# A change to a kernel

A Trainium2 kernel in Tile. Each change is traced through the code before it is run; then its result is given, and at the end why.

## The inputs

From the reference program:

~~~python
D_MODEL = 1024
BATCH = 1
SEQ = 512
DEPTH = 2
ATT_HEADS = 8
ATT_HEAD_DIM = 64
ATT_WIDTH = ATT_HEADS * ATT_HEAD_DIM
DILATED_PATTERNS = ((128, 1), (512, 4), (2048, 16))
ATT_BLOCK = 128
ROPE_THETA = 500000.0
ROPE_DIM = ATT_HEAD_DIM // 4
MLSTM_HEADS = 4
MLSTM_HEAD_DIM = 128
MLSTM_WIDTH = MLSTM_HEADS * MLSTM_HEAD_DIM
MLSTM_CHUNK = 64
CONV_WIDTH = 4
FORGET_BIAS = 3.0
D_FF = 4 * D_MODEL
NORM_EPS = 1e-6
COL_AQ = 0
COL_AK = COL_AQ + ATT_WIDTH
COL_AV = COL_AK + ATT_WIDTH
COL_MQ = COL_AV + ATT_WIDTH
COL_MK = COL_MQ + MLSTM_WIDTH
COL_MV = COL_MK + MLSTM_WIDTH
COL_MO = COL_MV + MLSTM_WIDTH
COL_MI = COL_MO + MLSTM_WIDTH
COL_MF = COL_MI + MLSTM_HEADS
COL_GA = COL_MF + MLSTM_HEADS
COL_GB = COL_GA + D_MODEL
D_IN = COL_GB + D_MODEL
GRID_W = 64
CTX_LEN = 256
N_MIXERS = 4
Q_BLOCK = 128
ROPE_BASE = 10000.0
EPS = 1e-6
F32 = jnp.float32
MLA_HEADS = 16
MLA_Q_RANK = 384
MLA_KV_RANK = 256
MLA_NOPE = 64
MLA_ROPE = 32
MLA_V = 64
MLA_WIDTH = MLA_HEADS * MLA_V
def setup_inputs(seed=0):
    out = dict(first_inputs(seed))
    for name, value in second_inputs(seed + 1).items():
        if name != "x":
            out[name + "_2"] = value
    return out
def setup_inputs(seed=0):
    import zlib
    import numpy as np
    out = dict(_drawn_inputs(seed))
    spreads = {}
    factors = {'conv_b': 5.617,
     'mlstm_norm_w': 2.667,
     'ada_b_2': 2.739,
     'mla_q_norm_2': 8.0,
     'mla_w_uq_2': 3.212,
     'mla_kv_norm_2': 8.0,
     'gla_b_gf_2': 6.236,
     'gla_b_gb_2': 7.545,
     'gla_o_norm_2': 5.84}
    for name, (base, spread) in spreads.items():
        noise = np.random.default_rng([zlib.crc32(name.encode()), seed]).standard_normal(out[name].shape)
        drawn = base * np.exp(spread * noise) if base else spread * noise
        out[name] = __import__('jax').numpy.asarray(drawn.astype(out[name].dtype))
    for name, factor in factors.items():
        out[name] = (out[name] * factor).astype(out[name].dtype)
    return out
~~~

## The kernel

This version passes the check below. Parts that the changes do not touch are left out, as marked.

~~~python
import itertools
import math
from contextlib import ExitStack
import numpy as np
import concourse.bass as bass
import concourse.tile as tile
from concourse import mybir
F32 = mybir.dt.float32
F32R = mybir.dt.float32r
I32 = mybir.dt.int32
U32 = mybir.dt.uint32
AF = mybir.ActivationFunctionType
OP = mybir.AluOpType
# ... lines 14 to 25 left out
def _wide(w, k0, c0, n=512):
    return w[k0 * 128:(k0 + 2) * 128, c0:c0 + n].reshape(2, 128, n).transpose(1, 0, 2).reshape(128, 2 * n)
def _cols(v):
    return v.reshape(-1, 128).T
def pack_layer(a, l):
    w = a["w_in"][l]
    u = [_wide(w, k, c) for c in (C_AQ, C_AK, C_AV, C_MV) for k in (0, 2, 4, 6)]
    for h in range(4):
        u += [_tall(w, c + 128 * h) for c in (C_MQ, C_MK, C_MO)]
    pa, pb, wo = a["w_proj_att"][l], a["w_proj_mlstm"][l], a["w_out"][l]
    for kh in range(2):
        for j in range(4 * kh, 4 * kh + 4):
            u += [_tall(w, C_GA + 128 * j), _tall(w, C_GB + 128 * j),
                  np.concatenate([_tall(pa, 128 * j), _tall(pb, 128 * j)], axis=1)]
        for ch in range(2):
            u += [_wide(wo, 4 * kh + k, 512 * ch) for k in (0, 2)]
    f1, f2 = a["w_ff1"][l], a["w_ff2"][l]
    for b in range(9):
        if b < 8:
            u += [_tall(f1, 512 * b + 128 * j) for j in range(4)]
        if b:
            for ch in range(2):
                u += [_wide(f2, 4 * (b - 1) + k, 512 * ch) for k in (0, 2)]
# ... lines 49 to 56 left out
def pack_mla(a):
    w, uq, ukv, wo = (a[f"mla_{n}_2"][0] for n in ("w_in", "w_uq", "w_ukv", "w_out"))
    u = [_wide(w, 2 * k, 0, 384) for k in range(4)] + [_wide(w, 2 * k, 384, 288) for k in range(4)]
# ... lines 60 to 62 left out
    q = uq.reshape(384, 16, 96)
    swap = q[:, :, 64:96].reshape(384, 16, 2, 2, 8)[:, :, :, ::-1].reshape(384, 16, 32)
    q = np.concatenate([q, swap], axis=2).reshape(384, 2048)
    for p in range(8):
        if p % 4 == 0:
            u.append(np.concatenate([_tall(kn, 128 * (p + j)) for j in range(4)], axis=1))
# ... lines 69 to 75 stand in the diff
    k, q = ([_tall(w, c + 128 * h) for h in range(4)] for c in (512, 0))
    v, gate, o = ([[_wide(m, 2 * i, c + 512 * b) for i in range(4)] for b in range(2)]
                  for m, c in ((w, 1024), (w, 2048), (wo, 0)))
    u = [_tall(np.tile(w[:, 3072:3104], (1, 4)), 0)] + k + q[0:2] + v[0] + [q[2]] + v[1] + [q[3]]
    return _units(u + gate[0] + gate[1] + o[0] + o[1])
def _units(u):
    m = np.zeros((len(u), 128, 1024), np.float32)
    for i, x in enumerate(u):
# ... lines 84 to 90 left out
def constants():
    i = np.arange(128)
    c = {"ident": np.eye(128, dtype=np.float32)}
# ... lines 94 to 97 left out
    inv = np.float32(500000.0) ** (-np.arange(0, 16, 2, dtype=np.float32) / np.float32(16))
    n = np.arange(512, dtype=np.int32)
    iv = np.float32(10000.0) ** (-np.arange(8, dtype=np.float32) / np.float32(8))
# ... lines 101 to 106 left out
    c["spread"] = np.zeros((8, 2, 128), np.float32)
    for h in range(4):
        c["spread"][h, 0, 32 * h] = c["spread"][4 + h, 1, 32 * h] = 1.0
# ... lines 110 to 143 left out
class Prog:
    def __init__(self, tc, A, ctx):
        self.tc, self.nc, self.A, self.ctx = tc, tc.nc, A, ctx
        self.const = self.pool("const", 1)
        self.res = self.pool("res", 1)
        self.raw = self.pool("raw", 2)
        self.spl = self.pool("spl", 4)
        self.sm = self.pool("sm", 4)
        self.mhalf = self.const.tile([128, 4], F32, name="mhalf")
        self.nc.gpsimd.memset(self.mhalf, -0.5)
        self.zero = self.const.tile([128, 1], F32, name="zero")
        self.nc.gpsimd.memset(self.zero, 0.0)
        self.ident = self.load(self.const, "k_ident", [128, 128], "ident")
    def pool(self, name, bufs, stack=None, **kw):
        return (stack or self.ctx).enter_context(self.tc.tile_pool(name=name, bufs=bufs, reuse_waits="tile", **kw))
    def load(self, pool, key, shape, name, dtype=F32, ap=None, **kw):
        t = pool.tile(shape, dtype, name=name, **kw)
        self.nc.sync.dma_start(t, self.A[key] if ap is None else ap)
        return t
    def rows(self, pool, ap, n, name, **kw):
        t = pool.tile([128, n], F32, name=name, **kw)
        self.nc.sync.dma_start(t, bass.AP(tensor=ap.tensor, offset=ap.offset, ap=[[0, 128], [1, n]]))
        return t
    def psum(self, st, **banks):
        self.ps = {k: (self.pool("ps" + k, n, st, space=PSUM), 512 * b) for k, (n, b) in banks.items()}
    def bank(self, k):
# ... lines 170 to 181 left out
    def split(self, hi, lo, src, scale=None):
# ... lines 183 to 195 left out
            raw = self.raw.tile([128, 1024], F32, name="raw")
            self.nc.sync.dma_start(raw[:, 0:n], units[i][:, 0:n])
            w = self.spl.tile([128, 2, 1024], F32R, name="spl")
# ... lines 199 to 204 left out
        mm(ps, lh, rh, start=start, stop=False)
        mm(ps, lh, rl, start=False, stop=False)
        mm(ps, ll, rh, start=False, stop=stop)
# ... lines 208 to 215 left out
    def norm_T(self, xs, wbc, pool, tag, dst, t):
        nc = self.nc
        xn = pool.tile([128, 1024], F32, name="xn", tag=tag)
        ssq = self.sm.tile([128, 1], F32, name="ssq")
        nc.scalar.activation(xn, xs[t], AF.Square, accum_out=ssq)
        r = self.rstd(ssq, D)
        nc.vector.scalar_tensor_tensor(xn, xs[t], r, wbc, op0=OP.mult, op1=OP.mult)
        for g in range(2):
            ps = self.bankT()
            for k in range(4):
                nc.tensor.transpose(ps[:, k * 128:(k + 1) * 128], xn[:, (4 * g + k) * 128:(4 * g + k + 1) * 128], self.ident)
            self.split(dst[g][:, 0, :, t * 128:(t + 1) * 128], dst[g][:, 1, :, t * 128:(t + 1) * 128],
                       ps.rearrange("p (k n) -> p k n", k=4))
def rms(P, dst, x, row, junk):
    ssq = P.sm.tile([128, 1], F32, name="ssq")
    P.nc.scalar.activation(junk, x, AF.Square, accum_out=ssq)
    r = P.rstd(ssq, D)
    P.nc.vector.scalar_tensor_tensor(dst, x, r, row, op0=OP.mult, op1=OP.mult)
def act_of(tiles):
    return lambda k: (tiles[k // 4][:, 0, k % 4], tiles[k // 4][:, 1, k % 4])
def trig_tables(P, ck):
    nc = P.nc
    pos = P.load(ck, "pos", [128, 4], "pos", I32)
    inv = P.load(ck, "k_inv", [128, 8], "inv")
    posf = ck.tile([128, 4], F32, name="posf")
    nc.vector.tensor_copy(posf, pos)
    ang = ck.tile([128, 2, 4, 8], F32, name="ang")
# ... lines 243 to 245 left out
    p1, p2 = 6.28125, 0.0019340515136718750
    p3 = 2.0 * math.pi - p1 - p2
    rn = ck.tile([128, 2, 4, 8], F32, name="rn")
    magic = 12582912.0
    nc.vector.tensor_scalar(rn[:, 0], ang[:, 0], 1.0 / (2.0 * math.pi), magic, op0=OP.mult, op1=OP.add)
    nc.vector.tensor_scalar(rn[:, 1], ang[:, 1], 1.0 / (2.0 * math.pi), 0.25, op0=OP.mult, op1=OP.add)
    nc.vector.tensor_scalar(rn[:, 1], rn[:, 1], magic, None, op0=OP.add)
    nc.vector.tensor_scalar(rn, rn, magic, None, op0=OP.subtract)
    for p in (p1, p2, p3):
        nc.vector.scalar_tensor_tensor(ang, rn, -p, ang, op0=OP.mult, op1=OP.add)
    nc.vector.tensor_scalar(ang[:, 1], ang[:, 1], math.pi / 2, None, op0=OP.add)
    nc.vector.tensor_scalar(ang, ang, 3.1415925, -3.1415925, op0=OP.min, op1=OP.max)
# ... lines 258 to 268 stand in the diff
    pp = P.pool("pp", 3, st)
    ck = P.pool("ck1", 1, st)
    dil = P.load(ck, "k_dil", [128, 512], "dil")
    anti = P.load(ck, "k_anti", [128, 128], "anti")
    for l in range(2):
        W = P.stream(f"wl{l}")
        if l == 0:
            norm = Norm(P, xs, A["norm_mix_w"][0], one, tmp, big)
            for t in range(4):
                norm(t)
        act = act_of(norm.dst)
        cl = P.load(tmp, f"cl{l}", [128, 73], "cl")
        b_qk, cw, cb = cl[:, 0:8], cl[:, 8:40], cl[:, 40:48]
        hb = tmp.tile([128, 24], F32, name="hb")
        nc.vector.tensor_scalar(hb, cl[:, 48:72], 0.5, None, op0=OP.mult)
        hb_mo, hb_ga, hb_gb, h_nw = hb[:, 0:4], hb[:, 4:12], hb[:, 12:20], hb[:, 20:24]
        def wide_z(c, evac):
            b = P.rows(one, A["b_in"][l][c:c + 512], 512, "bias")
            us = [W() for _ in range(4)]
            for t in range(4):
                ps = P.bankA()
                wide_acc(P, ps, us, act, t, 8)
                evac(t, ps, b)
        def tall(ps, w, a, ks, n0=0, n1=512, off=0):
            u = w.rearrange("p s (k n) -> p s k n", n=128)
            for i, k in enumerate(ks):
# ... lines 295 to 301 stand in the diff
            if l == 0 and i == 0:
                sin_b, cos_b = trig_tables(P, ck)
            if i < 2:
                z = dst.rearrange("p t (h d) -> p t h d", d=64)
                t1, t2 = z[:, :, :, 0:8], z[:, :, :, 8:16]
                ro = one.tile([128, 4, 4, 8, 8], F32, name="ro", tag="q4")
# ... lines 308 to 312 left out
                nc.vector.tensor_tensor(t2, ro[:, 2], ro[:, 3], op=OP.add)
        graw = one.tile([128, 64], F32, name="graw")
        nc.sync.dma_start(graw, A[f"wg{l}"])
        gw = one.tile([128, 2, 8, 8], F32R, name="gw")
        P.split(gw[:, 0], gw[:, 1], graw.rearrange("p (k n) -> p k n", n=8))
        psg = P.bankA()
        for k in range(8):
            hi, lo = act(k)
            P.mm3(psg[0:8], gw[:, 0, k], gw[:, 1, k], hi, lo, k == 0, k == 7)
        spread8 = P.load(one, "k_spread", [8, 2, 128], "spread8", tag="som")
        gz = one.tile([8, 512], F32, name="gz", tag="Mr")
        nc.scalar.activation(gz, psg[0:8], AF.Identity, bias=cl[0:8, 72:73])
        psr = [P.bankT() for _ in range(2)]
        for a in range(2):
            nc.tensor.matmul(psr[a], spread8[:, a], gz, start=True, stop=True)
        sp = one.tile([128, 512], F32, name="sp", tag="Mb")
        nc.scalar.activation(sp, psr[1], AF.Abs)
        nc.scalar.activation(sp, sp, AF.Exp, scale=-1.0)
        nc.scalar.activation(sp, sp, AF.Ln, bias=1.0)
        nc.vector.scalar_tensor_tensor(sp, psr[1], 0.0, sp, op0=OP.min, op1=OP.subtract)
        ar = one.tile([128, 2, 512], F32, name="ar", tag="q4")
        zb = P.zero.to_broadcast([128, 512])
        nc.vector.tensor_tensor_scan(ar[:, 1], sp, zb, 0.0, op0=OP.add, op1=OP.add)
        nc.vector.tensor_tensor(ar[:, 0], psr[0], ar[:, 1], op=OP.subtract)
        Mr = one.tile([128, 512], F32, name="Mr", tag="Mr")
        nc.vector.tensor_tensor_scan(Mr, ar[:, 0], zb, 0.0, op0=OP.max, op1=OP.max)
        nc.vector.scalar_tensor_tensor(ar[:, 1], ar[:, 1], -1.0, Mr, op0=OP.mult, op1=OP.subtract)
        psc = [P.bankT() for _ in range(2)]
# ... lines 341 to 344 left out
        aT = one.tile([128, 4, 4], F32, name="aT")
        nc.vector.tensor_copy(aT, pcv[0][:, :, :, 0])
        eT = one.tile([128, 4, 4], F32, name="eT")
        nc.scalar.activation(eT, pcv[1][:, :, :, 0], AF.Exp)
        mv = vp.tile([128, 4, 4, 129], F32, name="mv", tag="mv")
        nc.gpsimd.memset(mv[:, :, :, 128], 1.0)
        def put_mv(t, ps, b):
# ... lines 352 to 359 stand in the diff
            for hh in range(2):
                hs = slice(64 * hh, 64 * hh + 64)
                q = slice(t * 128, (t + 1) * 128)
                pss = P.bankS()
                P.mm3(pss[:, 0:w], qT[hs, 0, q], qT[hs, 1, q], kT[hs, 0, 0:w], kT[hs, 1, 0:w], True, True)
                p = pp.tile([128, 512], F32, name="p")
                mx = P.sm.tile([128, 1], F32, name="mx")
                nc.vector.tensor_tensor_reduce(p[:, 0:n], pss[:, 0:n], dil[:, 512 - n:512], 1.0, NEG, OP.add, OP.max, mx)
                nc.vector.tensor_scalar(mx, mx, -1.0, None, op0=OP.mult)
                sl = P.sm.tile([128, 1], F32, name="sl")
# ... lines 370 to 374 left out
        def weigh(hp, t, ps):
# ... lines 376 to 379 left out
            for p in ps:
# ... lines 381 to 383 left out
                pts.append(tmp.tile([128, 512], F32, name="pt"))
                nc.scalar.activation(pts[-1][:, 0:n], psp[:, 0:n], AF.Copy)
            for k in range(t + 1):
                for hh in range(2):
                    h = 2 * hp + hh
                    nc.tensor.matmul(weigh.o[64 * hh:64 * hh + 64, t * 128:(t + 1) * 128], av[:, k, h * 64:(h + 1) * 64],
                                     pts[hh][:, k * 128:(k + 1) * 128], start=(k == 0), stop=(k == t))
            if t == 3:
                P.split(yaT[:, 0, hp], yaT[:, 1, hp], weigh.o)
        def attention():
            before = None
            for hp in range(4):
                parts = []
                for i, (name, tag, scale) in enumerate((("qT", "q4", 0.125), ("kT", "k4", None))):
# ... lines 398 to 402 left out
                for t in range(4):
# ... lines 404 to 406 left out
                    before = now
# ... lines 408 to 410 left out
        def mlstm():
            for h in range(4):
# ... lines 413 to 444 left out
                def scores(t):
                    pss = P.bankS()
                    dt = tmp.tile([128, 4, 128], F32, name="dt")
                    for s in range(t + 1):
                        nc.tensor.matmul(pss[:, s * 128:(s + 1) * 128], mk[:, s * 128:(s + 1) * 128],
                                         mq[:, t * 128:(t + 1) * 128], start=True, stop=True)
                        nc.scalar.activation(dt[:, s], Md[:, t] if s == t else Mb[:, t * 128:(t + 1) * 128], AF.Exp,
                                             scale=-1.0, bias=aT[:, s, h:h + 1])
# ... lines 453 to 456 left out
                def values(t, dt):
# ... lines 458 to 460 left out
                    for s in range(t + 1):
                        nc.tensor.matmul(ps[:, t % 2, 0:129], dt[:, s], mv[:, s, h], start=(s == 0), stop=(s == t))
                    if t % 2 == 0:
                        return
                    rd = P.sm.tile([128, 2], F32, name="rd")
# ... lines 466 to 468 left out
                    ssq = P.sm.tile([128, 2], F32, name="ssq4")
                    for i in range(2):
                        nc.scalar.activation(hn[:, t2 + i], ps[:, i, 0:128], AF.Square, scale=rd[:, i:i + 1],
# ... lines 472 to 483 left out
                for t in range(4):
                    nc.tensor.transpose(pst[:, t * 128:(t + 1) * 128], hn[:, t], P.ident)
                y = tmp.tile([128, 512], F32, name="yf", tag="yf")
                nc.vector.tensor_tensor(y, pst, som, op=OP.mult)
                P.split(ybT[:, 0, h], ybT[:, 1, h], y)
# ... lines 489 to 495 stand in the diff
                    ps = P.bankA()
                    tall(ps, W(), act, range(8))
                    g = (tmp if j % 2 else pp).tile([128, 512], F32, name="tg", tag="pt" if j % 2 else "p")
                    nc.scalar.activation(g, ps, AF.Tanh, scale=0.5, bias=b[:, j:j + 1])
                    tg.append(g)
                w = W()
                mm = []
                for i, a in enumerate((ya, yb)):
                    ps = P.bankA()
                    tall(ps, w, a, range(4), off=4 * i)
                    nc.vector.scalar_tensor_tensor(tg[i], tg[i], 1.0, ps, op0=OP.add, op1=OP.mult)
                nc.vector.tensor_tensor(tg[0], tg[0], tg[1], op=OP.add)
                P.split(mx_T[:, 0, j % 4], mx_T[:, 1, j % 4], tg[0])
# ... lines 509 to 524 stand in the diff
                        ps = P.bankA()
                        tall(ps, ws[j] if ws else W(), act2, range(8), n0, n1)
                        r = tmp.tile([128, 512], F32, name="r", tag="yf")[:, n0:n1]
# ... lines 528 to 551 stand in the diff
def add_wide(P, W, a, xs, scale, done=None):
    us = {}
    order = [(ch, t) for ch in range(2) for t in range(4)]
    for ch, t in sorted(order, key=lambda p: p[::-1]) if done else order:
        if ch not in us:
            us[ch] = [W() for _ in range(2)]
        ps = P.bankA()
        wide_acc(P, ps, us[ch], a, t, 4)
        xv = xs[t][:, ch * 512:(ch + 1) * 512]
        P.nc.vector.scalar_tensor_tensor(xv, ps, scale, xv, op0=OP.mult, op1=OP.add)
        if done and ch:
            done(t)
def alternate(*parts):
    parts = list(parts)
    while parts:
        parts = [p for p in parts if next(p, parts) is not parts]
def wide_acc(P, ps, us, a, t, nk):
    for k in range(nk):
        hi, lo = a(k)
        u = us[k // 2].rearrange("p s (k n) -> p s k n", k=2)
        P.mm3(ps, hi[:, t * 128:(t + 1) * 128], lo[:, t * 128:(t + 1) * 128],
              u[:, 0, k % 2], u[:, 1, k % 2], k == 0, k == nk - 1)
class Modulation:
    def __init__(self, P):
        nc, A = P.nc, P.A
        self.P = P
        sb = P.const
        cv = P.load(sb, "cvec", [128, 8, 2], "cvec")
        self.cond = sb.tile([128, 8, 32], F32, name="cond")
        nc.gpsimd.memset(self.cond, 0.0)
        th = sb.tile([128, 8, 2], F32, name="cth")
        nc.scalar.activation(th, cv, AF.Tanh, scale=0.5)
        nc.vector.scalar_tensor_tensor(th, th, 1.0, cv, op0=OP.add, op1=OP.mult)
        nc.vector.tensor_scalar(self.cond[:, :, 0:2], th, 0.5, None, op0=OP.mult)
        self.sel = P.load(sb, "k_sel2", [128, 2], "sel2")
        self.ab = P.load(sb, "ada_b", [128, 2, 24], "ada_b")
        self.w = [None, None]
        self.m = [sb.tile([128, 24, 2], F32, name=f"mod{i}") for i in range(2)]
    def fetch(self, i, g, pool):
        w = pool.tile([128, 4, 512], F32, name="ada", tag=("mv", "av")[g % 2])
        self.P.nc.scalar.dma_start(w.rearrange("p k n -> p (k n)"), self.P.A[f"ada{i}"][g])
        self.w[g % 2] = w
    def use(self, i, g, pool, tag):
        P, nc = self.P, self.P.nc
        n, half = g // 2, g % 2
        if half == 0:
            self.ps = P.bankO()
        w = self.w[g % 2]
        for q in range(4):
            nc.tensor.matmul(self.ps[32 * q:32 * q + 32], self.cond[:, 4 * half + q], w[:, q],
                             start=(half == 0), stop=(half == 1))
        if half == 0:
            return
        m = pool.tile([128, 512], F32, name="mrow", tag=tag)
        nc.scalar.activation(m, self.ps, AF.Copy)
        pt = P.bankT()
        for j in range(4):
            nc.tensor.matmul(pt[:, 2 * j:2 * j + 2], m[:, j * 128:(j + 1) * 128], self.sel, start=True, stop=True)
        nc.vector.tensor_tensor(self.m[i][:, 4 * n:4 * n + 4], pt[:, 0:8].rearrange("p (j c) -> p j c", c=2),
                                self.ab[:, i, 4 * n:4 * n + 4, None].to_broadcast([128, 4, 2]), op=OP.add)
def spread(P, dst, cols):
    nc = P.nc
    for g in range(2):
        ps = P.bankT()
# ... lines 616 to 631 stand in the diff
        for g in range(2):
            ps = P.bankT()
            for k in range(4):
                nc.tensor.transpose(ps[:, k * 128:(k + 1) * 128], xn[:, (4 * g + k) * 128:(4 * g + k + 1) * 128], P.ident)
            for k in range(4 * g, 4 * g + 4):
                hi, lo = (v[:, o] for v in self.all(k, t > 3))
                v, b = ps[:, k % 4 * 128:(k % 4 + 1) * 128], shift[:, k:k + 1]
                nc.scalar.activation(hi, v, AF.Identity, bias=b)
                nc.vector.scalar_tensor_tensor(lo, v, b, f32(hi), op0=OP.add, op1=OP.subtract)
    def all(self, k, ctx):
        v = self.c[:, :, k] if ctx else self.x[k // 4][:, :, k % 4]
        return v[:, 0], v[:, 1]
    def still(self, t, k):
        return tuple(v[:, t % 4 * 128:(t % 4 + 1) * 128] for v in self.all(k, t > 3))
def wide(P, us, still, nk, n, tiles, evac, bank=None):
    later = None
    for t in tiles:
        ps = (bank or P.bankA)()
        for k in range(nk):
            hi, lo = still(t, k)
            u = us[k // 2][:, :, 0:2 * n].rearrange("p s (k n) -> p s k n", n=n)
            P.mm3(ps[:, 0:n], hi, lo, u[:, 0, k % 2], u[:, 1, k % 2], k == 0, k == nk - 1)
        if later:
            later()
# ... lines 656 to 667 stand in the diff
    spread(P, g, col)
def rotate(P, pool, v, tab):
    nc = P.nc
    z = v.rearrange("p (a b c) -> p a b c", a=2, b=2)
    x1, x2 = z[:, :, 0], z[:, :, 1]
    ro = pool.tile([128, 4, 2, 8], F32, name="ro")
    for i, (x, f) in enumerate(((x1, 0), (x2, 1), (x2, 0), (x1, 1))):
        nc.vector.tensor_tensor(ro[:, i], x, tab[:, f], op=OP.mult)
    nc.vector.tensor_tensor(x1, ro[:, 0], ro[:, 1], op=OP.subtract)
# ... lines 677 to 692 stand in the diff
    with ExitStack() as s1:
        P.psum(s1, A=(4, 1), T=(2, 1))
# ... lines 695 to 711 stand in the diff
                ssq = P.sm.tile([128, 1], F32, name="ssq")
                nc.scalar.activation(z[:, 0:n], ps[:, 0:n], AF.Square, accum_out=ssq)
                r = P.rstd(ssq, n)
                nc.vector.scalar_tensor_tensor(z[:, 0:n], ps[:, 0:n], r, row, op0=OP.mult, op1=OP.mult)
                if n == 256:
                    v = kr[:, 64 + 32 * t:96 + 32 * t]
                    nc.vector.tensor_copy(v, ps[:, 256:288])
                    if t < 4:
                        rotate(P, tmp, v, rope[:, t])
                def later():
                    pt = P.bankT()
                    for k in range(n // 128):
                        nc.tensor.transpose(pt[:, k * 128:(k + 1) * 128], z[:, k * 128:(k + 1) * 128], P.ident)
                    o = slice(t * 128, (t + 1) * 128)
                    P.split(dst[:, 0, :, o], dst[:, 1, :, o], pt[:, 0:n].rearrange("p (k n) -> p k n", n=128))
                return later
            return evac
        us = [W(768) for _ in range(4)]
        wide(P, us, H.still, 8, 384, TILES, low_rank(384, qn_row, cqT))
        us = [W(576) for _ in range(4)]
        wide(P, us, H.still, 8, 288, TILES, low_rank(256, kn_row, ckT))
        for j in range(8):
            w = W().rearrange("p s (k n) -> p s k n", k=8)
            for c, o, n in PARTS:
                ps = P.bankA()[:, 0:n]
                for k in range(8):
                    P.mm3(ps, w[:, 0, k], w[:, 1, k], *H.all(k, c), k == 0, k == 7)
# ... lines 739 to 751 stand in the diff
            return next(banks)()
        for c, o, n in PARTS:
            pt = P.bankT()
            for t in range(n // 128):
                c0 = 32 * (o // 128 + t)
                nc.tensor.transpose(pt[0:96, t * 128:(t + 1) * 128], kr[:, c0:c0 + 96], P.ident)
            for kT in kTs:
                P.split(kT[64:96, 0, o:o + n], kT[64:96, 1, o:o + n], pt[64:96, 0:n])
        def prepare(hp, bank=P.bankT):
            if hp % 4 == 0:
                prepare.kw = W().rearrange("p s (j k n) -> p s j k n", j=4, k=2)
            kw, qw = prepare.kw, W(768)[:, :, 0:768].rearrange("p s (i k n) -> p s i k n", i=2, k=3)
            qTs[hp] = [qp.tile([96, 2, 768], F32R, name="qT") for _ in range(2)]
            for c, o, n in PARTS:
                ps = bank()[:, 0:n]
                for k in range(2):
                    P.mm3(ps[:, 0:n], kw[:, 0, hp % 4, k], kw[:, 1, hp % 4, k],
                          ckT[:, 0, k, o:o + n], ckT[:, 1, k, o:o + n], k == 0, k == 1)
                for i in range(2):
                    kT = kTs[(2 * hp + i) % 4]
                    P.split(kT[0:64, 0, o:o + n], kT[0:64, 1, o:o + n], ps[64 * i:64 * i + 64, 0:n])
                yield
            for i in range(2):
                for c, o, n in PARTS:
                    ps = bank()[:, 0:n]
# ... lines 777 to 779 left out
                    if not c:
                        nc.vector.tensor_tensor(tab[0:32], ps[96:128], tab[96:128], op=OP.mult)
                        nc.vector.tensor_tensor(ps[64:96], ps[64:96], tab[64:96], op=OP.mult)
                        nc.vector.tensor_tensor(ps[64:96], ps[64:96], tab[0:32], op=OP.add)
                    qT = qTs[hp][i]
                    P.split(qT[:, 0, o:o + n], qT[:, 1, o:o + n], ps[0:96, 0:n], scale=96 ** -0.5)
                    yield
        qTs = {}
        alternate(prepare(0, bank))
        for b in range(2):
            us = [W()]
# ... lines 791 to 794 left out
        def softmax(hp, c, t0):
            two, m, c0 = (2, 256, 512) if c else (1, 768, 0)
            ps = []
            for i in range(2):
                qT, kT = qTs[hp][i], kTs[(2 * hp + i) % 4]
# ... lines 800 to 819 left out
        def weigh(hp, c, t0, ps):
# ... lines 821 to 824 left out
            for p in ps:
                pt = kp.tile([128, 768], F32, name="pt")
# ... lines 827 to 833 left out
            for t in range(two):
                for k in range(m // 128):
                    for i in range(2):
                        h = 2 * hp + i
                        nc.tensor.matmul(weigh.o[64 * i:64 * i + 64, (t0 + t) * 128:(t0 + t + 1) * 128],
                                         V[4 * c + k][:, h * 64:(h + 1) * 64],
# ... lines 840 to 842 left out
            if (t0 + two) * 128 == n:
                v = sg[hp][:, c0:c0 + n]
                nc.vector.tensor_tensor(v, v, weigh.o[:, 0:n], op=OP.mult)
        steps = [(hp, c, t) for hp in range(8) for c, t in ((1, 0), (0, 0), (0, 1), (0, 2), (0, 3))]
        before = None
        for hp, c, t in steps:
            if c:
                ready = prepare(hp + 1) if hp < 7 else iter(())
            now = (hp, c, t, softmax(hp, c, t))
            next(ready, None)
            if before:
                weigh(*before)
# ... lines 855 to 910 stand in the diff
    gwr = right.tile([128, 1792], F32R, name="gwr", tag="s0")
    gw, rT = gwr[:, 0:1024], gwr[:, 1024:1792]
    nc.scalar.activation(gw, gw_raw, AF.Copy)
    for p in (32, 96):
        nc.vector.tensor_tensor(gw[p:p + 32], gw_raw[p:p + 32], f32(gw[p:p + 32]), op=OP.subtract)
    qk = [right.tile([128, 3, 512], F32, name=f"qk{h}") for h in range(4)]
    kc = [accp.tile([128, 2, 256], F32, name="kc", tag="acc") for _ in range(2)]
    def tall(w, c, n):
        u = w.rearrange("p s (k n) -> p s k n", k=8)
        ps = P.bankA()[:, 0:n]
        for k in range(8):
            P.mm3(ps, u[:, 0, k], u[:, 1, k], *H.all(k, c), k == 0, k == 7)
        return ps
    def put_r(w, c, o, n):
        ps = tall(w, c, n)
        nc.scalar.activation(rT[:, o:o + n], ps, AF.Copy)
        nc.vector.tensor_tensor(rT[64:128, o:o + n], ps[64:128], f32(rT[64:128, o:o + n]), op=OP.subtract)
    def put_k(h, w, c, o, n):
        ps = tall(w, c, n)
        nc.scalar.activation(kc[h // 2][:, h % 2] if c else qk[h][:, 2], ps, AF.Copy)
    def put_q(h):
        nc.scalar.activation(qk[h][:, 1], tall(W(), 0, 512), AF.Copy, scale=128 ** -0.5)
    ws = [W() for _ in range(4)]
# ... lines 934 to 937 left out
    w = W()
    for c, o, n in PARTS:
        put_k(3, w, c, o, n)
    eg = [right.tile([128, 2, 512], F32, name=f"eg{h}") for h in range(4)]
    ex = right.tile([128, 8, 512], F32, name="ex", tag="vx")
    gc = right.tile([128, 8, 256], F32, name="gc", tag="kd")
    ec = right.tile([128, 8, 256], F32, name="ec", tag="vc")
    for i in range(8):
        for c, o, n in PARTS:
            g, e = (gc[:, i], ec[:, i]) if c else (eg[i % 4][:, i // 4], ex[:, i])
            ps = bank()[:, 0:n]
# ... lines 949 to 952 left out
        nc.scalar.activation(e, e, AF.Exp, scale=-1.0)
    for e in (ex, ec):
        nc.scalar.activation(e, e, AF.Ln, bias=1.0)
# ... lines 956 to 963 left out
    def of_ctx():
        nc.vector.tensor_tensor(gc, gc, ec, op=OP.subtract)
        pc = right.tile([128, 8, 256], F32, name="pc", tag="vc")
# ... lines 967 to 986 left out
    def dense():
# ... lines 988 to 991 left out
        for b in range(2):
            us = [W() for _ in range(4)]
# ... lines 994 to 1005 left out
        sg = gate[0] = left.tile([128, 4, 1024], F32, name="sg")
        for b in range(2):
            us = [W() for _ in range(4)]
            for t in range(4):
                v = sg[:, t, b * 512:(b + 1) * 512]
                def put(t, ps):
                    nc.scalar.activation(v, ps, AF.Tanh, scale=0.5)
                    nc.vector.scalar_tensor_tensor(v, v, 1.0, ps, op0=OP.add, op1=OP.mult)
                wide(P, us, H.still, 8, 512, (t,), put)
                yield
    held = {}
# ... lines 1017 to 1021 left out
        ps = bank().rearrange("p (t n) -> p t n", t=4)
# ... lines 1023 to 1059 left out
        held[h] = acc, kb, tot
    def tail(h):
# ... lines 1062 to 1088 left out
        ssq = P.sm.tile([128, 4], F32, name="ssq4")
# ... lines 1090 to 1094 left out
        held[h] = on
        yield
    alternate(itertools.chain(levels(0), levels(1), tail(0), levels(2), tail(1), levels(3), tail(2), tail(3)), dense())
    sg = gate[0]
    G = right.tile([128, 1024], F32, name="G", tag="qk0")
    gate_row(P, G, mod, 0)
    row = P.rows(right, A["final_g"][0], 1024, "frow", tag="qk1")
    oT = [left.tile([128, 2, 4, 512], F32R, name="oT", tag=f"hx{g}") for g in range(2)]
    for g in range(2):
        for h in (2 * g, 2 * g + 1):
            v = sg[:, :, h * 256:(h + 1) * 256]
            nc.vector.tensor_tensor(v, v, held[h], op=OP.mult)
        for t in range(4):
            ps = P.bankT()
            for k in range(4):
                nc.tensor.transpose(ps[:, k * 128:(k + 1) * 128], sg[:, t, (4 * g + k) * 128:(4 * g + k + 1) * 128], P.ident)
            d = oT[g][:, :, :, t * 128:(t + 1) * 128]
            P.split(d[:, 0], d[:, 1], ps.rearrange("p (k n) -> p k n", k=4))
    for b in range(2):
        us = [W() for _ in range(4)]
        def evac(t, ps):
            c = slice(b * 512, (b + 1) * 512)
            y = accp.tile([128, 512], F32, name="y", tag="acc")
            nc.vector.tensor_tensor(y, ps, G[:, c], op=OP.mult)
            nc.vector.tensor_tensor(xs[t][:, c], xs[t][:, c], y, op=OP.add)
            if b:
                rms(P, xs[t], xs[t], row, right.tile([128, 1024], F32, name="sq", tag=f"qk{2 + t % 2}"))
                nc.sync.dma_start(out[t * 128:(t + 1) * 128], xs[t])
        wide(P, us, lambda t, k: tuple(oT[k // 4][:, s, k % 4, t * 128:(t + 1) * 128] for s in range(2)), 8, 512, range(4), evac)
    st.close()
def program(tc, A, out):
    with ExitStack() as ctx:
# ... lines 1127 to 1135 stand in the diff
    from concourse.bass_utils import run_bass_kernel_spmd
    arrays = layout({k: np.asarray(v) for k, v in inputs.items()})
    nc = bacc.Bacc("TRN2", target_bir_lowering=False, num_devices=1)
    A = {k: nc.dram_tensor(f"in_{k}", v.shape, mybir.dt.from_np(v.dtype), kind="ExternalInput").ap()
         for k, v in arrays.items()}
    out = nc.dram_tensor("out_0", _OUT, F32, kind="ExternalOutput").ap()
    with tile.TileContext(nc) as tc:
        program(tc, A, out.rearrange("b s d -> (b s) d"))
    r = run_bass_kernel_spmd(nc, [{f"in_{k}": v for k, v in arrays.items()}], core_ids=[0])
    return r.results[0]["out_0"]
~~~

## The check

Each version is built for the chip and then run in the instruction-level simulator with its race detector on. The run must end, and the outputs must be finite and agree with the reference within bounds. A version can fail by a data race, a semaphore race, a deadlock, NaN or inf, wrong values, a read of memory that it has not written, or a refusal by the build. The simulator fills memory that was never written with NaN and refuses most reads of bytes that still belong to an earlier tile. Tile gives a tile its slot at its first write; tiles of one tag take their slots in the order in which the code first writes them, while other ready work may be reordered; a deadlock over slots is found when the kernel is built.

## Change 1, to the kernel above

~~~diff
--- before.py
+++ after.py
@@ -69,7 +69,7 @@
         u.append(np.concatenate([_tall(q, 256 * p), _tall(q, 256 * p + 128)], axis=1))
         if p == 0:
             u += [_wide(v, 0, 512 * b) for b in range(2)]
-    u += [_wide(wo, 2 * k, 512 * b) for b in range(2) for k in range(4)]
+    u += [_wide(wo, 4 * kh + k, 512 * ch) for kh in range(2) for ch in range(2) for k in (0, 2)]
     return _units(u)
 def pack_gla(a):
     w, wo = a["gla_w_in_2"][0], a["gla_w_out_2"][0]
@@ -258,11 +258,14 @@
     trig = ck.tile([128, 2, 4, 8], F32, name="trig")
     nc.scalar.activation(trig, ang, AF.Sin)
     return tuple(trig[:, i][:, :, None, :].to_broadcast([128, 4, 8, 8]) for i in range(2))
-def first_block(P, xs, mod=None, debug=None):
+def first_block(P, xs, mod, pool):
     nc, tc, A = P.nc, P.tc, P.A
     st = ExitStack()
     P.psum(st, A=(2, 1), S=(2, 1), T=(3, 1), O=(1, 1))
-    big = P.pool("big", 5, st, side="right")
+    rest = P.pool("big", 2, st, side="right")
+    count = itertools.count(1)
+    def big(dtype=F32R):
+        return (pool if next(count) % 5 < 3 else rest).tile([128, 2, 4, 512], dtype, name="big")
     vp = P.pool("vp", 1, st)
     tmp = P.pool("tmp", 2, st)
     one = P.pool("one", 1, st)
@@ -295,7 +298,7 @@
                 hi, lo = a(k)
                 P.mm3(ps[:, n0:n1], u[:, 0, off + i], u[:, 1, off + i], hi[:, n0:n1], lo[:, n0:n1],
                       i == 0, i == len(ks) - 1)
-        qk = big.tile([128, 2, 4, 512], F32, name="big")
+        qk = big(F32)
         av = vp.tile([128, 4, 512], F32, name="av", tag="av")
         for i, (c, dst) in enumerate(((C_AQ, qk[:, 0]), (C_AK, qk[:, 1]), (C_AV, av))):
             wide_z(c, lambda t, ps, b: nc.vector.tensor_tensor(dst[:, t], ps, b, op=OP.add))
@@ -352,8 +355,8 @@
             nc.vector.tensor_tensor(mv[:, t, :, 0:128], ps.rearrange("p (h n) -> p h n", h=4),
                                     b.rearrange("p (h n) -> p h n", h=4), op=OP.add)
         wide_z(C_MV, put_mv)
-        yaT = big.tile([128, 2, 4, 512], F32R, name="big")
-        ybT = big.tile([128, 2, 4, 512], F32R, name="big")
+        yaT = big()
+        ybT = big()
         def softmax(hp, t, qT, kT):
             n, w = (t + 1) * 128, max(256, (t + 1) * 128)
             ps = []
@@ -489,7 +492,7 @@
         alternate(attention(), mlstm())
         ya, yb = act_of([yaT]), act_of([ybT])
         for kh in range(2):
-            mx_T = big.tile([128, 2, 4, 512], F32R, name="big")
+            mx_T = big()
             for j in range(4 * kh, 4 * kh + 4):
                 tg = []
                 for b in (hb_ga, hb_gb):
@@ -509,16 +512,13 @@
             if kh:
                 norm = Norm(P, xs, A["norm_mlp_w"][l], one, tmp, big)
             add_wide(P, W, act_of([mx_T]), xs, 0.5, norm if kh else None)
-        if debug == "mix":
-            return st
         act2 = act_of(norm.dst)
-        if mod:
-            for g in range(2):
-                mod.fetch(l, g, vp)
+        for g in range(2):
+            mod.fetch(l, g, vp)
         fs = {}
         for b in range(9):
             if b < 8:
-                fs[b] = big.tile([128, 2, 4, 512], F32R, name="big")
+                fs[b] = big()
                 ws = [W() for _ in range(4)] if b == 0 else None
                 for n0, n1 in ((0, 256), (256, 512)) if b == 0 else ((0, 512),):
                     for j in range(4):
@@ -528,24 +528,35 @@
                         nc.scalar.activation(r, ps[:, n0:n1], AF.Relu)
                         nc.vector.tensor_tensor(r, r, r, op=OP.mult)
                         P.split(fs[b][:, 0, j, n0:n1], fs[b][:, 1, j, n0:n1], r)
-            if mod:
-                for g in range(12 * b // 9, 12 * (b + 1) // 9):
-                    mod.use(l, g, tmp, "u")
-                    if g + 2 < 12:
-                        mod.fetch(l, g + 2, vp)
+            for g in range(12 * b // 9, 12 * (b + 1) // 9):
+                mod.use(l, g, tmp, "u")
+                if g + 2 < 12:
+                    mod.fetch(l, g + 2, vp)
+            done = None
+            if b == 7 and l == 1:
+                H = Tokens(*(big() for _ in range(3)))
+                enter = Entry(P, H, mod.m[0], A["norm_g"][0], one, "q4", tmp, "qm")
+                enter.scale(1)
+                for t in range(2):
+                    ct = P.load(tmp, None, [128, 1024], "ct", ap=A["ctx"][t * 128:(t + 1) * 128], tag="qm")
+                    enter(4 + t, ct)
+            if b == 8:
+                if l == 0:
+                    norm = done = Norm(P, xs, A["norm_mix_w"][1], one, tmp, big)
+                else:
+                    enter.scale(0)
+                    enter.before = P.rows(one, A["final_norm_w"][0], 1024, "frow", tag="k4")
+                    def done(t):
+                        enter(t, xs[t])
             if b:
-                if b == 8 and l == 0:
-                    norm = Norm(P, xs, A["norm_mix_w"][1], one, tmp, big)
-                add_wide(P, W, act_of([fs.pop(b - 1)]), xs, 1.0, (None if b < 8 else norm if l == 0 else lambda t: None))
+                add_wide(P, W, act_of([fs.pop(b - 1)]), xs, 1.0, done)
         assert W.state["i"] == A[f"wl{l}"].shape[0]
-        if debug == "layer":
-            return st
     st.close()
-    return None
+    return H
 class Norm:
     def __init__(self, P, xs, w, one, tmp, big):
         self.wbc = P.rows(one, w, 1024, "wbc", tag="k4")
-        self.dst = [big.tile([128, 2, 4, 512], F32R, name="big") for _ in range(2)]
+        self.dst = [big() for _ in range(2)]
         self.P, self.xs, self.tmp = P, xs, tmp
     def __call__(self, t):
         self.P.norm_T(self.xs, self.wbc, self.tmp, "qm", self.dst, t)
@@ -616,16 +627,9 @@
         for k in range(4):
             nc.tensor.transpose(ps[:, k * 128:(k + 1) * 128], cols[:, 4 * g + k:4 * g + k + 1].to_broadcast([128, 128]), P.ident)
         nc.scalar.activation(dst[:, g * 512:(g + 1) * 512], ps, AF.Copy)
-def normed(P, xt, row, pool, before=None):
-    xn = pool.tile([128, 1024], F32, name="xn", tag="w")
-    if before is not None:
-        rms(P, xt, xt, before, xn)
-    rms(P, xn, xt, row, xn)
-    return xn
 class Tokens:
-    def __init__(self, p0, pc, p1, tag="hc"):
-        self.c = pc.tile([128, 2, 8, 256], F32R, name="hc", tag=tag)
-        self.x = [p.tile([128, 2, 4, 512], F32R, name=f"hx{g}") for g, p in enumerate((p0, p1))]
+    def __init__(self, c, x0, x1):
+        self.c, self.x = c.rearrange("p a b n -> p (a b n)").rearrange("p (a b n) -> p a b n", a=2, b=8), (x0, x1)
     def put(self, P, xn, t, shift):
         nc = P.nc
         o = slice(t % 4 * 128, (t % 4 + 1) * 128)
@@ -656,12 +660,24 @@
         later = evac(t, ps[:, 0:n])
     if later:
         later()
-def scale_row(P, pool, mod, norm_col, c):
-    row = pool.tile([128, 1024], F32, name="row", tag="row")
-    col = P.sm.tile([128, 8], F32, name="acol")
-    P.nc.vector.scalar_tensor_tensor(col, mod[:, 8:16, c], 1.0, norm_col, op0=OP.add, op1=OP.mult)
-    spread(P, row, col)
-    return row
+class Entry:
+    def __init__(self, P, H, mod, norm_g, pool, tag, work, work_tag):
+        self.P, self.H, self.mod = P, H, mod
+        self.gcol = P.load(pool, None, [128, 8], "gcol", ap=norm_g)
+        self.pool, self.tag, self.work, self.work_tag = pool, tag, work, work_tag
+        self.row, self.before = {}, None
+    def scale(self, c):
+        row = self.row[c] = self.pool.tile([128, 1024], F32, name="row", tag=self.tag)
+        col = self.P.sm.tile([128, 8], F32, name="acol")
+        self.P.nc.vector.scalar_tensor_tensor(col, self.mod[:, 8:16, c], 1.0, self.gcol, op0=OP.add, op1=OP.mult)
+        spread(self.P, row, col)
+    def __call__(self, t, x):
+        P, c = self.P, int(t > 3)
+        xn = self.work.tile([128, 1024], F32, name="xn", tag=self.work_tag)
+        if self.before is not None:
+            rms(P, x, x, self.before, xn)
+        rms(P, xn, x, self.row[c], xn)
+        self.H.put(P, xn, t, self.mod[:, 0:8, c])
 def gate_row(P, g, mod, c):
     col = P.sm.tile([128, 8], F32, name="acol")
     P.nc.vector.tensor_scalar(col, mod[:, 16:24, c], 0.5, None, op0=OP.mult)
@@ -677,16 +693,17 @@
     nc.vector.tensor_tensor(x2, ro[:, 2], ro[:, 3], op=OP.add)
 TILES = (4, 5, 0, 1, 2, 3)
 PARTS = ((1, 512, 256), (0, 0, 512))
-def mla(P, xs, mod):
+def mla(P, xs, mod, H, before, keep):
     nc, A = P.nc, P.A
-    keep, st = ExitStack(), ExitStack()
     right = P.pool("mr", 1, keep, side="right")
     cqT = right.tile([128, 2, 3, 768], F32R, name="cqT", tag="cq")
     ckT = right.tile([128, 2, 2, 768], F32R, name="ckT", tag="ck")
     sgp = P.pool("ms", 8, keep, side="right")
     sg = [sgp.tile([128, 768], F32, name="sg") for _ in range(8)]
     W = P.stream("mla")
-    ck = P.pool("mc", 1, st)
+    vp = P.pool("mv", 6, keep, side="right")
+    st = ExitStack()
+    ck = P.pool("mc", 1, st, side="right")
     kr = ck.tile([128, 256], F32, name="kr")
     nc.gpsimd.memset(kr[:, 0:64], 0.0)
     rope = P.load(ck, "k_grid", [128, 4, 2, 2, 8], "grid")
@@ -695,17 +712,6 @@
         tmp, h1 = P.pool("m1t", 2, s1), P.pool("m1h", 1, s1)
         qn_row = P.rows(h1, A["mla_q_norm"][0], 384, "qn")
         kn_row = P.rows(h1, A["mla_kv_norm"][0], 256, "kn")
-        gcol = P.load(h1, "norm_g", [128, 8], "gcol", ap=A["norm_g"][0])
-        w3, rp = P.pool("m1w", 3, s1), P.pool("m1r", 3, s1)
-        H = Tokens(h1, P.pool("m1c", 1, s1), P.pool("m1x", 1, s1))
-        row = scale_row(P, rp, mod, gcol, 1)
-        for t in (0, 1):
-            ct = P.load(w3, None, [128, 1024], "ct", ap=A["ctx"][t * 128:(t + 1) * 128], tag="w")
-            H.put(P, normed(P, ct, row, w3), 4 + t, mod[:, 0:8, 1])
-        frow = P.rows(rp, A["final_norm_w"][0], 1024, "frow", tag="row")
-        row = scale_row(P, rp, mod, gcol, 0)
-        for t in range(4):
-            H.put(P, normed(P, xs[t], row, w3, frow), t, mod[:, 0:8, 0])
         def low_rank(n, row, dst):
             def evac(t, ps):
                 z = tmp.tile([128, 384], F32, name="lr")
@@ -739,13 +745,14 @@
                 v = sg[j][:, o:o + n]
                 nc.scalar.activation(v, ps, AF.Tanh, scale=0.5)
                 nc.vector.scalar_tensor_tensor(v, v, 1.0, ps, op0=OP.add, op1=OP.mult)
-    with ExitStack() as s2:
+    before.close()
+    with st as s2:
         P.psum(s2, S=(2, 2), T=(3, 1), O=(1, 1))
-        one = P.pool("m2o", 1, s2)
-        kTs = [one.tile([96, 2, 768], F32R, name=f"kT{i}") for i in range(4)]
+        kp, pp, one, qp = (P.pool(*x, s2) for x in (("m2k", 3), ("m2p", 3), ("m2o", 1), ("m2q", 4)))
+        kTs = [one.tile([96, 2, 768], F32R, name=f"kT{i}") for i in (2, 3, 0, 1)]
+        kTs = kTs[2:] + kTs[:2]
         tab = one.tile([128, 512], F32, name="tab")
         nc.sync.dma_start(tab[64:128], A["k_gridT"])
-        kp, qp, pp, vp = (P.pool(*x, s2) for x in (("m2k", 3), ("m2q", 4), ("m2p", 3), ("m2v", 6)))
         V = [vp.tile([128, 1024], F32, name="V") for _ in range(6)]
         banks = itertools.cycle((P.bankS, P.bankT, P.bankS))
         def bank():
@@ -855,56 +862,59 @@
             before = now
             next(ready, None)
         weigh(*before)
-        hi = right.tile([128, 6, 768], F32R, name="hi", tag="cq")
-        hi = [hi[:, j] for j in range(6)] + [vp.tile([128, 768], F32R, name="hi", tag="V") for _ in range(2)]
-        lo = [(sgp if hp else vp).tile([128, 768], F32R, name="lo", tag="sg" if hp else "V") for hp in range(8)]
+    hi = right.tile([128, 6, 768], F32R, name="hi", tag="cq")
+    hi = [hi[:, j] for j in range(6)] + [vp.tile([128, 768], F32R, name="hi", tag="V") for _ in range(2)]
+    lo = [(sgp if hp else vp).tile([128, 768], F32R, name="lo", tag="sg" if hp else "V") for hp in range(8)]
+    cs = right.tile([128, 2, 1024], F32, name="cs", tag="ck")
+    def finish(done):
         for hp in range(8):
             P.split(hi[hp], lo[hp], sg[hp])
-        cs = right.tile([128, 2, 1024], F32, name="cs", tag="ck")
         nc.sync.dma_start(cs, A["ctx"].rearrange("(t p) n -> p t n", p=128))
         G = {}
         for c in (1, 0):
             G[c] = vp.tile([128, 1024], F32, name="G", tag="V")
             gate_row(P, G[c], mod, c)
-        def still(t, k):
-            return tuple(v[k][:, t * 128:(t + 1) * 128] for v in (hi, lo))
-        for b in range(2):
-            us = [W() for _ in range(4)]
-            def evac(t, ps):
-                c = slice(b * 512, (b + 1) * 512)
-                y = vp.tile([128, 512], F32, name="y", tag="V")
-                nc.vector.tensor_tensor(y, ps, G[int(t > 3)][:, c], op=OP.mult)
+        for kh in range(2):
+            us = {}
+            order = [(ch, t) for ch in range(2) for t in TILES]
+            for ch, t in [(ch, t) for t in TILES for ch in range(2)] if kh else order:
+                if ch not in us:
+                    us[ch] = [W() for _ in range(2)]
+                c = slice(ch * 512, (ch + 1) * 512)
                 dst = xs[t] if t < 4 else cs[:, t - 4]
-                nc.vector.tensor_tensor(dst[:, c], dst[:, c], y, op=OP.add)
-            wide(P, us, still, 8, 512, TILES, evac, bank)
-    st.close()
-    return cs, keep
+                def evac(t, ps):
+                    y = vp.tile([128, 512], F32, name="y", tag="V")
+                    nc.vector.tensor_tensor(y, ps, G[int(t > 3)][:, c], op=OP.mult)
+                    nc.vector.tensor_tensor(dst[:, c], dst[:, c], y, op=OP.add)
+                wide(P, us[ch], lambda t, k: tuple(v[4 * kh + k][:, t * 128:(t + 1) * 128] for v in (hi, lo)), 4, 512,
+                     (t,), evac)
+                if kh and ch:
+                    done(t, dst)
+    return finish
 def view(ap, offset, *dims):
     return bass.AP(tensor=ap.tensor, offset=ap.offset + offset, ap=[list(ap.ap[0])] + [list(d) for d in dims])
-def gla(P, xs, cs, keep, mod, out):
+def gla(P, xs, finish, keep, mod, out):
     nc, A = P.nc, P.A
     st = ExitStack()
     P.psum(st, A=(2, 1), O=(1, 2), L=(1, 1), T=(2, 1), M=(1, 1))
     banks = itertools.cycle("LM")
     def bank():
         return P.bank(next(banks))
+    left = P.pool("gl", 1, st)
+    H = Tokens(*(left.tile([128, 2, 4, 512], F32R, name=n, tag=n) for n in ("sg", "hx0", "hx1")))
+    with ExitStack() as s1:
+        rp, w2 = P.pool("g1r", 2, s1), P.pool("g1w", 2, s1)
+        enter = Entry(P, H, mod, A["norm_g"][1], rp, "row", w2, "w")
+        for c in (1, 0):
+            enter.scale(c)
+        finish(enter)
+    keep.close()
     W = P.stream("gla")
-    left = P.pool("gl", 1, st)
     bg = P.load(left, "gla_b", [128, 8], "bg")
     mask_f = P.load(P.raw, "k_levels", [128, 7, 128], "levels", tag="raw")
     mask = left.tile([128, 7, 128], mybir.dt.uint8, name="mask")
     nc.vector.tensor_copy(mask, mask_f)
     on_row = P.rows(left, A["gla_o_norm"][0], 256, "on_row")
-    H = Tokens(left, left, left, "sg")
-    with ExitStack() as s1:
-        w3, rp = P.pool("g1w", 3, s1), P.pool("g1r", 2, s1)
-        gcol = P.load(w3, "norm_g", [128, 8], "gcol", ap=A["norm_g"][1], bufs=1)
-        rows = [scale_row(P, rp, mod, gcol, c) for c in range(2)]
-        for t in (4, 5):
-            H.put(P, normed(P, cs[:, t - 4], rows[1], w3), t, mod[:, 0:8, 1])
-        keep.close()
-        for t in range(4):
-            H.put(P, normed(P, xs[t], rows[0], w3), t, mod[:, 0:8, 0])
     right = P.pool("gr", 1, st, side="right")
     kbp, accp, kap = (P.pool(n, 2, st, side="right") for n in ("gkb", "gacc", "gka"))
     gw_raw = P.load(P.raw, "gla_g", [128, 1024], "gw_raw", tag="raw")
@@ -1127,9 +1137,10 @@
         P = Prog(tc, A, ctx)
         xs = [P.load(P.res, None, [128, 1024], f"x{t}", ap=A["x"][t * 128:(t + 1) * 128]) for t in range(4)]
         mod = Modulation(P)
-        first_block(P, xs, mod)
-        cs, keep = mla(P, xs, mod.m[0])
-        gla(P, xs, cs, keep, mod.m[1], out)
+        before, keep = ExitStack(), ExitStack()
+        H = first_block(P, xs, mod, P.pool("hx", 3, before))
+        finish = mla(P, xs, mod.m[0], H, before, keep)
+        gla(P, xs, finish, keep, mod.m[1], out)
 _OUT = (1, 512, 1024)
 def kernel(**inputs):
     import concourse.bacc as bacc
~~~

### Trace

1. The hunks in order.
- `pack_mla`: the order of the eight `wo` units becomes (kh, ch, k).
- `first_block`: the 5-slot pool `big` becomes `rest` (2, right) plus `hx` (3, passed in), chosen by a counter. Call sites of `big` change.
- FF loop: `mod` becomes unconditional. `H` and `Entry` are built at b=7, l=1, and `done` at b=8.
- `Tokens` takes three ready tiles. `Entry` replaces `normed` and `scale_row`.
- `mla`: `H` arrives from outside, pool `mv` moves to the right side under `keep`, `mc` moves right, the `kTs` creation order changes, and `before.close()` is added.
- The output projection becomes `finish(done)`, run inside `gla` on its PSUM banks. `keep.close()` follows it. `program` is rewired.

2. Does the counter reproduce a rotation of five? `next(count) % 5 < 3` starts at 1: calls 1, 2 go to hx, 3, 4 to rest, 5, 6, 7 to hx, 8, 9 to rest. Within hx the sequence 1, 2, 5, 6, 7, 10 reuses call n−5 each time (6 after 1, 7 after 2, 10 after 5). Rest gives 8 after 3 and 9 after 4. So every call reuses the slot of call n−5, as a five-slot ring does.

3. Calls by hand. Layer 0: norm 1–2, qk 3, yaT 4, ybT 5, mx 6 and 7, MLP norm 8–9, fs[0..7] 10–17, next norm 18–19. Layer 1: qk 20, ya 21, yb 22, mx 23–24, norm 25–26, fs 27–34, H 35–37.
The residues of 35, 36, 37 are 0, 1, 2, so all three H tiles lie in hx, the pool that outlives `st.close()`. They replace 30, 31, 32, that is fs[3], fs[4], fs[5], consumed by `add_wide` at b=4, 5, 6. At b=7 the live tiles are fs[6]=33 and fs[7]=34, both in rest. First writes run c (t=4, 5), then x0 and x1 (t=0), which is creation order. No slot waits on later work.

4. Middle trip: call 18 takes the slot of 13 = fs[3] and call 19 that of 14 = fs[4] at l=0, b=8; both are already popped and consumed. fs[7]=17 is the operand at that point and sits in a different slot. This closes.

5. Who writes what `Entry` reads? `Entry(P, H, mod.m[0], A["norm_g"][0], one, "q4", tmp, "qm")` runs in layer 1. `mod.use(l, g, ...)` with l=0 filled m[0] for g=0..11 during layer 0, so both shift and scale exist. `gcol` is loaded by DMA. At b=7 the range is g=9, odd, so the open O bank has just been evacuated, and `spread` uses T banks anyway.

6. Can `one` with one buffer hold two rows under "q4"? row[1] is read only by `enter(4, ct)` and `enter(5, ct)`, both coded at b=7. `enter.scale(0)` is coded at b=8, so row[0] waits on earlier readers only. `frow` takes "k4" after the MLP norm's `wbc` has served its last token. Each is 4096 bytes, as `ro`, `ar` and `wbc` are.

7. "qm" has two slots. First writes are ct, xn, ct, xn. The second ct needs the first ct's slot, released after `rms` reads it; the second xn needs the first xn's release after its transposes. At b=8 only xn is used. No cycle.

8. Is xs[t] normalised too early at b=8? With `done` set, `add_wide` sorts by t, and `if done and ch: done(t)` comes after both halves of that token. `rms(P, x, x, self.before, xn)` then `rms(P, xn, x, self.row[c], xn)` is the removed `normed` sequence. The two W calls per ch still arrive ch0 then ch1. At b=7 `done=None` restores the ch-major order, with the same unit order.

9. `Tokens.c`: the tile has 2·4·512 = 4096 elements; split with a=2, b=8 gives n=256. The partition dim stays dim 0. `self.c[:, :, k]` is [128, 2, 256], and t=4, 5 write columns 0–127 and 128–255, the full context read by `PARTS`.

10. Pool lifetimes. On the left, hx is opened before `first_block`'s pools, since it is an argument. `m1t` and `m1h` stack above it, and `s1` ends before `before.close()`. `H.still` and `H.all` are last read inside `s1`. On the right, mr, ms, mv lie under `keep`, mc on top under `st`, which closes first. Stack order holds. PSUM is 6, then 8 (4+3+1), then 8 in `gla` (2+2+1+2+1).
`kTs[2:] + kTs[:2]` turns (2, 3, 0, 1) back into (0, 1, 2, 3).

11. Does `finish` fit beside `gla`'s left pools?
- keep: 18432 + 12288 + 24576 + 24576 = 79872 bytes.
- visible `gl`: three tags of 16384, mask 896, on_row 1024, bg 32 = 51104.
- `g1r` and `g1w`: 8192 + 64 + 8192 = 16448.
- above the base: 147424.

The second MLA phase needs 79872 + mc 1536 + pt 9216 + kTs 24576 + tab 2048 + qT 24576, plus the three-slot `pp` (9216 if its tile is 768 wide) = 151040 above the same base. That set is unchanged from the passing version, where mv was merely on the other side. `finish` needs about 3.6 KB less, so it fits unless hidden `gl` tiles exceed that. `first_block` gains only `gcol`, 32 bytes; its total cannot be formed.

12. Weights in `finish`. The pack emits, per kh, ch0 (k=0, 2), then ch1. kh=0 is ch-major: two W calls at ch0's first tile, two at ch1's. kh=1 is tile-major: at t=4, ch0's two, then ch1's two. Both match. Four live units equal the four `spl` slots. `wide` with nk=4 uses `us[k // 2]`, and `still` reads `v[4 * kh + k]`, the right rows.
`evac` reads c and dst as closures, but `wide` calls it before the loop moves on; it returns None, so nothing is deferred.

13. Slots of "V": lo[0], hi[6], hi[7], G[1], G[0] make five of six, leaving one for y, which is added into dst before the next y is written. In "sg", lo[1] is first written after the split of sg[0], so each lo takes a slot already freed. hi uses cq (6·768 = 4608 elements, equal to cqT), and cs uses ck after ckT's last read.

14. `done(t, dst)` fires at kh=1, ch=1, after all four additions into that token. Row tiles for both c exist through `enter.scale(c)`. cs is read there, before `keep.close()`. The order t=4, 5, 0..3 fills H.c then hx0, hx1. `W = P.stream("gla")` follows, so the units are not interleaved.

15. Weighing. No step leaves a fault. The riskiest new access is `mla` reading H from hx after `first_block` has closed its pools. It is closed by `Tokens(*(big() for _ in range(3)))` landing on calls 35–37 with residues 0, 1, 2. The residual doubt is space in left-out parts. The forecast is a pass.

Verdict before the run: it passes the check (chance of passing: 85 in 100).

### Result

The version deadlocked.

~~~text
DeadlockException: Deadlock detected!
Tile bias_6166 (needed by I-6167, InstDMACopy from kernel.py::165) is waiting for a slot of tag 'bias' (without tag= or offset=, a tile's tag is its name) of pool 'one' (bufs=1); all of that tag's slots are held by bias_6033.
Tile wbc_5803 (needed by I-5804, InstDMACopy from kernel.py::165) is waiting for a slot of tag 'k4' of pool 'one' (bufs=1); all of that tag's slots are held by wbc_3281.
Tile big_2347 (needed by I-2446, InstActivation from kernel.py::185) is waiting for a slot of tag 'big' (without tag= or offset=, a tile's tag is its name) of pool 'hx' (bufs=3); all of that tag's slots are held by big_137, big_138, big_838.
Tile tg_2710 (needed by I-2711, InstActivation from kernel.py::502) is waiting for a slot of tag 'pt' of pool 'tmp' (bufs=2); all of that tag's slots are held by tg_2478, tg_2678.
Tile spl_2884 (needed by I-2885, InstActivation from kernel.py::185) is waiting for a slot of tag 'spl' (without tag= or offset=, a tile's tag is its name) of pool 'spl' (bufs=4); all of that tag's slots are held by spl_2750, spl_2755, spl_2816, spl_2821.
Tile raw_2945 (needed by I-2946, InstDMACopy from kernel.py::197) is waiting for a slot of tag 'raw' (without tag= or offset=, a tile's tag is its name) of pool 'raw' (bufs=2); all of that tag's slots are held by raw_2882, raw_2914.
Tile mrow_4783 (needed by I-4784, InstActivation from kernel.py::617) is waiting for a slot of tag 'u' of pool 'tmp' (bufs=2); all of that tag's slots are held by mrow_3922, mrow_4216.
Tile O_5066 (needed by I-5067, InstMatmult from kernel.py::612) is waiting for a slot of tag 'O' (without tag= or offset=, a tile's tag is its name) of pool 'psO' (bufs=1); all of that tag's slots are held by O_4499.
Tile ada_5071 (needed by I-5072, InstDMACopy from kernel.py::603) is waiting for a slot of tag 'mv' of pool 'vp' (bufs=1); all of that tag's slots are held by ada_4504.
[cut]
~~~

## Trying a fix

The message, which is cut, has big_2347 waiting in hx for slots held by big_137, big_138 and big_838. By call count these are the first norm's pair (1, 2) and ybT (5); big_2347 is mx_T, call 6. All three holders are read again in gates and `tall(ps, w, a, ...)` at kh=1, after mx_T's first write. The free slot, qk's (3), is in rest. `next(count) % 5 < 3` set this off: the old pool handed out whichever slot was free, not call n−5's. The same slip recurs: fs[3] and fs[4] (13, 14) count on slots 8 and 9, the MLP norm read until b=7. The other waits are likely consequences. A repair must choose the pool by lifetime and leave H in hx; changing bufs would instead cost space.

~~~diff
--- before.py
+++ after.py
@@ -264,7 +264,6 @@
     P.psum(st, A=(2, 1), S=(2, 1), T=(3, 1), O=(1, 1))
     rest = P.pool("big", 2, st, side="right")
-    count = itertools.count(1)
-    def big(dtype=F32R):
-        return (pool if next(count) % 5 < 3 else rest).tile([128, 2, 4, 512], dtype, name="big")
+    def big(dtype=F32R, p=pool):
+        return p.tile([128, 2, 4, 512], dtype, name="big")
     vp = P.pool("vp", 1, st)
     tmp = P.pool("tmp", 2, st)
@@ -356,6 +355,6 @@
                                     b.rearrange("p (h n) -> p h n", h=4), op=OP.add)
         wide_z(C_MV, put_mv)
-        yaT = big()
-        ybT = big()
+        yaT = big(p=rest)
+        ybT = big(p=rest)
         def softmax(hp, t, qT, kT):
             n, w = (t + 1) * 128, max(256, (t + 1) * 128)
@@ -519,5 +518,5 @@
         for b in range(9):
             if b < 8:
-                fs[b] = big()
+                fs[b] = big(p=(rest, rest, pool)[b % 3])
                 ws = [W() for _ in range(4)] if b == 0 else None
                 for n0, n1 in ((0, 256), (256, 512)) if b == 0 else ((0, 512),):
~~~

In hx the norm pair plus qk or one mx_T makes three; the MLP norm replaces the old pair beside the last mx_T, and later shares hx with fs[2] or fs[5]. rest holds ya and yb, then at most two fs tiles. At b=7 fs[6] and fs[7] are in rest, so H.c, x0 and x1 fit hx as the norm pair is done. Pool sizes stay. The remaining risk is a later fault that this deadlock hid. Chance of passing: 85 in 100.

The patched version passed the check.

The run confirms that lifetime placement removes the reported wait and that no further fault shows in the check; the patched version was not run on a chip. It cures the fault and keeps the change's hand-over of `H`. Some freedom in slot choice goes: the MLP norm may no longer take the slots of `yaT` or `ybT`. The `fs` placement was not tested apart from the other edits, so its need is read from the code, not proven by a run.

## Why change 1 failed

The rule that decides the case: a tile waits until a slot of its own tag and pool is released, so a free slot in another pool cannot help. The message states it by naming tag, pool and holders. Before the change one five-slot pool let `mx_T` take the slot of `qk`. The gates of kh = 1 come after kh = 0's output projection, which needs `mx_T`, so the releasing readers never ran.

On a chip. The build stops while the instructions are being ordered, so no program exists and nothing reaches a chip.

The trace in hindsight. Step 2 went wrong: "So every call reuses the slot of call n−5, as a five-slot ring does." It took the passing pool for a ring and did not ask there whether call n−5 was dead; for call 6, call 1 was not.

Step 3's "No slot waits on later work" checked only the H tiles, and step 4's middle trip (calls 18 and 19) only the end of layer 0. Calls 13 and 14, whose slots that trip hands on, would themselves wait in `rest` for calls 8 and 9, the MLP norm that is read through b = 7. Step 15's "No step leaves a fault" carries these gaps into the forecast. Step 3's "They replace 30, 31, 32" rests on the same ring: calls 25 and 26, layer 1's MLP norm, also lie in `hx` and are read through b = 7. Only one `hx` slot is left for fs[3], fs[4] and fs[5], and call 31 would wait for call 30, whose reader at b = 4 is coded after call 31's first write.

In layer 1, calls 23 and 24 (`mx_T`) likewise meet the norm of calls 18 and 19, which fills `rest` and is read by the gates of both trips. None of these later conflicts was run alone. The patched version avoids them: both norm tiles and one `mx_T` fit `hx`, and during the feed-forward loop at most one `fs` tile lies there beside the norm.

To carry over. When one multi-slot pool is split into several, list for each new tile which tiles of its own pool are still to be read by code that comes after its first write, and see that they leave it a slot.
